# A change to a kernel

A Trainium2 kernel in Tile. Each change is traced through the code before it is run; then its result is given, and at the end why.

## The inputs

From the reference program:

~~~python
D_MODEL = 2048
BATCH = 1
SEQ = 512
DEPTH = 1
N_MIXERS = 3
GRID_W = 64
BRANCH_W = D_MODEL
NORM_EPS = 1e-6
POOL_WINDOWS = (2, 4, 8, 16)
N_POOL_GROUPS = 4
POOL_GROUP_DIM = BRANCH_W // N_POOL_GROUPS
GLA_HEADS = 4
GLA_KEY_W = D_MODEL // 2
GLA_VAL_W = BRANCH_W
GLA_DK = GLA_KEY_W // GLA_HEADS
GLA_DV = GLA_VAL_W // GLA_HEADS
GLA_LOWRANK = 16
GLA_TAU = 16.0
GLA_CHUNK = 64
ATTN_HEAD_DIM = 128
ATTN_HEADS = BRANCH_W // ATTN_HEAD_DIM
ATTN_KV_HEADS = 4
ATTN_GROUP = ATTN_HEADS // ATTN_KV_HEADS
ATTN_Q_W = ATTN_HEADS * ATTN_HEAD_DIM
ATTN_KV_W = ATTN_KV_HEADS * ATTN_HEAD_DIM
ATTN_BLOCK = 128
ROPE_AXIS_DIM = ATTN_HEAD_DIM // 2
ROPE_THETA = 10000.0
HEAD_DIM = 64
A_Q_HEADS = 12
A_KV_HEADS = 4
A_GROUP = A_Q_HEADS // A_KV_HEADS
WINDOW = 128
BLOCK = 128
B_HEADS = 12
C_HEADS = 4
C_HEAD_DIM = 128
MEM_TOKENS = 256
N_BRANCHES = 3
A_WIDTH = A_Q_HEADS * HEAD_DIM
A_KV_WIDTH = A_KV_HEADS * HEAD_DIM
B_WIDTH = B_HEADS * HEAD_DIM
C_WIDTH = C_HEADS * C_HEAD_DIM
def setup_inputs(seed=0):
    out = dict(first_inputs(seed))
    for name, value in second_inputs(seed + 1).items():
        if name != "x":
            out[name + "_2"] = value
    return out
def setup_inputs(seed=0):
    import zlib
    import numpy as np
    out = dict(_drawn_inputs(seed))
    spreads = {}
    factors = {'b_mod': 4.053,
     'pool_scale': 2.941,
     'norm_gain_2': 8.0,
     'mem_norm_gain_2': 8.0,
     'q_gain_a_2': 8.0,
     'k_gain_a_2': 8.0,
     'sinks_a_2': 200.0,
     'q_gain_b_2': 8.0,
     'k_gain_b_2': 8.0,
     'q_gain_c_2': 8.0,
     'k_gain_c_2': 8.0}
    for name, (base, spread) in spreads.items():
        noise = np.random.default_rng([zlib.crc32(name.encode()), seed]).standard_normal(out[name].shape)
        drawn = base * np.exp(spread * noise) if base else spread * noise
        out[name] = __import__('jax').numpy.asarray(drawn.astype(out[name].dtype))
    for name, factor in factors.items():
        out[name] = (out[name] * factor).astype(out[name].dtype)
    return out
~~~

## The kernel

This version passes the check below. Parts that the changes do not touch are left out, as marked.

~~~python
import numpy as np
from contextlib import ExitStack
import concourse.bass as bass
import concourse.tile as tile
from concourse import mybir
F32 = mybir.dt.float32
F32R = mybir.dt.float32r
AF = mybir.ActivationFunctionType
ALU = mybir.AluOpType
AX = mybir.AxisListType
PSUM = bass.MemoryType.PSUM
P = 128
D = 2048
T = 512
NT = T // P
NK = D // P
MEM = 256
EPS = 1e-6
NEG = -1e30
POOL_WINDOWS = (2, 4, 8, 16)
SLOPES = [float(v) for v in np.exp2(np.float32(-8.0) * np.arange(1, 13, dtype=np.float32) / np.float32(12))]
R_BMOD, R_C, R_PS, R_NG, R_MG, R_QA, R_KA, R_QB, R_KB, R_QC, R_KC = 0, 48, 64, 80, 96, 112, 113, 114, 115, 116, 117
NROWS = 118
QA, KA, VA, ZA, QB, KB, VB, ZB, FB, GL = 0, 768, 1024, 1280, 2048, 2816, 3584, 4352, 5120, 6156
class Stream:
    def __init__(self, nc, plan, raw, hl, bufs, ahead):
        self.nc, self.plan, self.hlp = nc, plan, hl
        self.raw, self.bufs, self.out = raw, bufs, 0
        self.ahead = ahead
        self.nd = self.ns = 0
        self.raws, self.ready, self.queue = {}, [], []
        self.gemv = None
        self.more, self.made = None, 0
    def lend(self, pool):
        self.more, self.ahead = pool, self.ahead + 2
    def give_back(self):
        self.more, self.ahead = None, self.ahead - 2
    def _dma(self):
        pool, w, row0, kc, n, segs, key = self.plan[self.nd]
        raw = self.raw.tile([P, 1024], F32, tag="raw", name="raw")
        v = raw[:, : kc * n].rearrange("p (j n) -> p j n", n=n)
        for c0, m, d0 in segs:
            src = w[row0 : row0 + kc * P, c0 : c0 + m].rearrange("(j p) n -> p j n", p=P)
            self.nc.sync.dma_start(v[:, :, d0 : d0 + m], src)
        self.raws[self.nd] = v
        self.out += 1
        self.nd += 1
    def pump(self):
        while self.nd < len(self.plan) and self.out < self.bufs:
            self._dma()
    def _piece(self):
        if not self.queue:
            self.pump()
            if self.ns >= self.nd:
# ... lines 55 to 64 left out
        if key is None:
            kc, n = v.shape[1], v.shape[2]
            hlp = self.more if self.more is not None and self.made % 6 > 3 else self.hlp
            self.made += 1
            hi = hlp.tile([P, 512], F32R, tag="whi", name="whi")
            lo = hlp.tile([P, 512], F32R, tag="wlo", name="wlo")
            h3 = hi[:, : kc * n].rearrange("p (j n) -> p j n", n=n)
            l3 = lo[:, : kc * n].rearrange("p (j n) -> p j n", n=n)
            self.nc.scalar.copy(h3, v)
            self.nc.vector.tensor_tensor(out=l3, in0=v, in1=h3.bitcast(F32), op=ALU.subtract)
# ... lines 75 to 81 left out
    def whole(self):
        self.pump()
        self.ns += 1
        return self.raws.pop(self.ns - 1)
    def done(self):
        self.out -= 1
        self.pump()
    def fill(self, n):
        while len(self.ready) < n and self._piece():
            pass
    def take(self, n=1):
        self.fill(n + self.ahead)
        r, self.ready = self.ready[:n], self.ready[n:]
        return r
def build(tc, nc, x, vecs, bgate, fg, sinks, bforget, w_mod, w_pin, w_grp, w_pout, mem, w_in, w_kv,
          w_ba, w_bb, w_bc, w_out, ident, tri, dmask, rel, csel, edge, out):
    es = ExitStack()
    with es:
        _build(es, tc, nc, x, vecs, bgate, fg, sinks, bforget, w_mod, w_pin, w_grp, w_pout, mem, w_in, w_kv,
               w_ba, w_bb, w_bc, w_out, ident, tri, dmask, rel, csel, edge, out)
def _build(es, tc, nc, x, vecs, bgate, fg, sinks, bforget, w_mod, w_pin, w_grp, w_pout, mem, w_in, w_kv,
           w_ba, w_bb, w_bc, w_out, ident, tri, dmask, rel, csel, edge, out):
    V, S, PE = nc.vector, nc.scalar, nc.tensor
    mult, add, sub, vmax, vmin = ALU.mult, ALU.add, ALU.subtract, ALU.max, ALU.min
    def r32(ap):
        return ap.bitcast(F32)
    plan = []
    def ent(w, kp, segs, n=512, kc=2, pool="S", key=None, row0=None):
        plan.append((pool, w, kp * kc * P if row0 is None else row0, kc, n, segs, key))
# ... lines 111 to 114 left out
    def plan_shift(n):
        for k, c in shifts[:n]:
            ent(w_mod, 0, [(1024 * c, 1024, 0)], n=1024, kc=1, row0=k * P, key=("s", c, k))
        del shifts[:n]
# ... lines 119 to 125 left out
    GRP = {2: {2: (0, 0), 5: (0, 1)}, 3: {2: (1, 0), 5: (1, 1)}, 4: {3: (2, 0), 6: (2, 1)}, 5: {3: (3, 0), 6: (3, 1)}}
    def plan_group(w, segs, n=512, grp={}, gate=None, shift=None):
        for kp in range(8):
            if gate is not None:
                ent(w_mod, kp, [(4096 + 512 * gate, 512, 0)], key=("g", gate, kp))
            ent(w, kp, segs, n=n)
            plan_shift(shift[kp] if shift else 0)
            if kp in grp:
                ent(w_grp, 0, [(0, 512, 0)], row0=512 * grp[kp][0] + 256 * grp[kp][1])
# ... lines 135 to 138 left out
    CG = [(5120, 346), (5466, 346), (5812, 344)]
# ... lines 140 to 147 left out
    BR = [(w_ba, 0, 3), (w_bb, 6, 3), (w_bc, 12, 2)]
    def plan_branch(cg, i):
        w, _, npair = BR[i]
        for kp in range(npair):
            ent(w, kp, [(512 * cg, 512, 0)])
# ... lines 153 to 160 left out
    base = es.enter_context(tc.tile_pool(name="base", bufs=1))
    rawp = es.enter_context(tc.tile_pool(name="rawp", bufs=3))
    hlp = es.enter_context(tc.tile_pool(name="hlp", bufs=4))
    psp = es.enter_context(tc.tile_pool(name="psp", bufs=1, space=PSUM))
    drp = es.enter_context(tc.tile_pool(name="drp", bufs=1, space=bass.MemoryType.DRAM))
    xg_d = drp.tile([T, D], F32, name="xg_d")
    idf = base.tile([P, P], F32, name="idf")
    cols = base.tile([P, NROWS], F32, name="cols")
    gains = base.tile([P, 4], F32, name="gains")
    ones = base.tile([P, P], F32, name="ones")
    csil = base.tile([P, NK], F32, name="csil")
    r12 = base.tile([P, NT], F32, name="r12")
    r1 = base.tile([P, NT], F32, name="r1")
    st2 = base.tile([P, 2, 4, NT], F32, name="st2")
    def bank(tag, name=None):
        return psp.tile([P, 512], F32, tag=tag, name=name or tag)
# ... lines 177 to 179 left out
    def advance(lane=0):
        side = lanes[lane]
        while side:
            try:
                next(side[0][0])
                return
            except StopIteration:
                side.pop(0)
    def step():
        for lane, side in enumerate(lanes):
            if side:
                credit[lane] += side[0][1]
                while side and credit[lane] >= 1:
                    credit[lane] -= 1
                    advance(lane)
    def drain(lane=0):
        while lanes[lane]:
            advance(lane)
    def aside(gen, rate=1.0, lane=0):
        lanes[lane].append((gen, rate))
    def mm(ps, lhsT, rhs, start=False, stop=False):
        PE.matmul(ps, lhsT=lhsT, rhs=rhs, start=start, stop=stop)
    def mm3(ps, sh, sl, mh, ml, start, stop):
        mm(ps, sh, mh, start=start)
        mm(ps, sh, ml)
        mm(ps, sl, mh, stop=stop)
    def tile_steps(banks, k0, one, first, last, evac):
        if last:
            halves = st.take(2)
            hc = halves[0][0].shape[1]
            for b, ps in enumerate(banks):
                for i, (wh, wl) in enumerate(halves):
                    for j in range(hc):
                        one(ps, b, k0 + i * hc + j, wh[:, j, :], wl[:, j, :], first and i + j == 0, i == 1 and j == hc - 1)
                        if (j % 2 or j == hc - 1) and (i == 0 or j < hc - 1):
                            step()
                if evac is not None:
                    evac(b, ps)
                step()
# ... lines 219 to 226 left out
    def chan_tile(banks, k0, ah, al, first, last, evac=None):
        def one(ps, b, k, wh, wl, start, stop):
            c = slice(b * P, (b + 1) * P)
            mm3(ps, wh[:, c], wl[:, c], ah[k], al[k], start, stop)
        tile_steps(banks, k0, one, first, last, evac)
    def tok_tile(banks, k0, ah, al, first, last, n=512, evac=None):
        def one(ps, b, k, wh, wl, start, stop):
            c = slice(b * P, (b + 1) * P)
            mm3(ps[:, :n], ah[k][:, c], al[k][:, c], wh[:, :n], wl[:, :n], start, stop)
        tile_steps(banks, k0, one, first, last, evac)
    def rsqrt(pool, y, ss, inv, n):
        a = pool.tile([P, n], F32, tag="rs_a", name="rs_a", bufs=2)
        t = pool.tile([P, n], F32, tag="rs_t", name="rs_t", bufs=2)
        V.tensor_scalar(out=a, in0=ss, scalar1=inv, scalar2=EPS, op0=mult, op1=add)
        S.activation(t, a, AF.Sqrt)
        V.reciprocal(y, t)
        V.tensor_tensor(out=t, in0=y, in1=y, op=mult)
        V.tensor_tensor(out=t, in0=t, in1=a, op=mult)
        V.tensor_scalar(out=t, in0=t, scalar1=-0.5, scalar2=1.5, op0=mult, op1=add)
        V.tensor_tensor(out=y, in0=y, in1=t, op=mult)
# ... lines 247 to 249 left out
    kvpool = kvp.enter_context(tc.tile_pool(name="kvp", bufs=1))
    mkv = kvpool.tile([P, 2, 1024], F32, name="mkv")
    yhs = ExitStack()
    yhp = yhs.enter_context(tc.tile_pool(name="yhp", bufs=1))
    xq = [yhp.tile([P, 4, T], F32, tag=f"yh{q}", name=f"xq{q}") for q in range(4)]
    xnT = [xq[k // 4][:, k % 4, :] for k in range(NK)]
    st.lend(yhs.enter_context(tc.tile_pool(name="hlx", bufs=2)))
    sacc = [yhp.tile([P, 1024], F32, tag=f"sacc{c}", name=f"sacc{c}") for c in range(2)]
    def shift_part(c, k, v):
        w, v = csil[:, k : k + 1], v[:, 0, :]
        if k == 0:
            V.tensor_scalar(out=sacc[c], in0=v, scalar1=w, scalar2=None, op0=mult)
        else:
            V.scalar_tensor_tensor(out=sacc[c], in0=v, scalar=w, in1=sacc[c], op0=mult, op1=add)
    p0 = ExitStack()
    a0 = p0.enter_context(tc.tile_pool(name="a0", bufs=1))
    mod = Stream(nc, mod_plan, p0.enter_context(tc.tile_pool(name="gp", bufs=9)), None, 9, 0)
    rows = a0.tile([P, P], F32, name="rows")
    def nat(w, i, q, tag):
        t = base.tile([P, T], F32, tag=tag, name="nat")
        nc.sync.dma_start(t, w[i * P : (i + 1) * P, q * T : (q + 1) * T])
        return t
# ... lines 272 to 283 left out
    def next_bank():
        nb[0] += 1
        return bank(S4[nb[0] % 3])
    memt = []
    def mem_pair(cp):
        b = next_bank()
        m = a0.tile([P, 2, MEM], F32, tag="memt", name="memt", bufs=4)
        for c in range(2):
            k = 2 * cp + c
            for i in range(2):
                PE.transpose(b[:, c * MEM + i * P : c * MEM + (i + 1) * P], mems[i][k // 4][:, (k % 4) * P : (k % 4 + 1) * P], idf)
        for c in range(2):
            k = 2 * cp + c
            S.activation(m[:, c, :], b[:, c * MEM : (c + 1) * MEM], AF.Copy, scale=cols[:, R_MG + k : R_MG + k + 1])
            memt.append(m[:, c, :])
    mem_pair(0)
    S.activation(csil, cols[:, R_C : R_C + NK], AF.Silu)
    bsc1 = a0.tile([P, NK], F32, name="bsc1")
    V.tensor_scalar(out=bsc1, in0=cols[:, R_BMOD + 16 : R_BMOD + 32], scalar1=1.0, scalar2=None, op0=add)
    for i, (r, d) in enumerate(((R_QA, 64), (R_QB, 64), (R_QC, 128))):
        V.tensor_scalar(out=gains[:, i : i + 1], in0=cols[:, r : r + 1], scalar1=float(np.float32(d) ** np.float32(-0.5)),
                        scalar2=None, op0=mult)
    mem_pair(1)
    ssq = a0.tile([P, 6, 4], F32, name="ssq")
    ssx = a0.tile([P, 6], F32, name="ssx")
    rx = a0.tile([P, 6], F32, name="rx")
    xts = [[] for _ in range(NT)]
    def squares(ts, i):
        for q, t in enumerate(ts):
            junk = a0.tile([P, T], F32, tag="junk", name="junk")
            S.activation(junk, t, AF.Square, accum_out=ssq[:, i, q : q + 1])
            if q % 2:
                yield
# ... lines 317 to 333 left out
    def mem_scales():
        for i in range(2):
            yield from squares(mems[i], 4 + i)
        V.tensor_reduce(out=ssx[:, 4:6], in_=ssq[:, 4:6, :], axis=AX.X, op=add)
        rsqrt(a0, rx[:, 4:6], ssx[:, 4:6], 1.0 / D, 2)
# ... lines 339 to 342 left out
    def gemv(key, v):
# ... lines 344 to 347 left out
        if j2 == 0:
            accs[g] = [a0.tile([P, 512], F32, tag=f"acc{e}", name="acc", bufs=2) for e in range(2)]
# ... lines 350 to 356 left out
    def col_sums(g):
        for q in range(4):
            for e in range(2):
                mm(colb[:, 4 * g + q : 4 * g + q + 1], accs[g][e][:, q * P : (q + 1) * P], ones[:, 0:1], start=e == 0, stop=e == 1)
    def make_xs(k):
        scl = a0.tile([P, 1], F32, tag="scl", name="scl", bufs=4)
        V.tensor_tensor(out=scl, in0=colb[:, k : k + 1], in1=bsc1[:, k : k + 1], op=add)
        S.activation(xnT[k], xnT[k], AF.Copy, scale=scl)
        S.copy(h_h[k], xnT[k])
    made = [0]
    def modulation():
        for q in range(5):
            for j in range(8):
                if q < 4:
                    mod._piece()
                    yield
                if not q:
                    continue
                if j == 1:
# ... lines 376 to 381 left out
                if 3 <= j < 7:
                    V.tensor_tensor(out=h_l[k - 1], in0=xnT[k - 1], in1=r32(h_h[k - 1]), op=sub)
                    made[0] += 1
                    yield
    st.gemv = mod.gemv = gemv
    mb = [[bank(M4[2 * c]), bank(M4[2 * c + 1])] for c in range(2)]
    def ev_mem(c):
        def ev(i, ps):
            V.tensor_scalar(out=mkv[:, i, c * 512 : (c + 1) * 512], in0=ps, scalar1=rx[:, 4 + i : 5 + i], scalar2=None, op0=mult)
        return ev
    def pace(rate):
        lanes[1][0] = (lanes[1][0][0], rate)
    for kp in range(8):
        if kp < 6:
            mem_pair(kp + 2)
        for c in range(2):
# ... lines 398 to 408 left out
            if i == 12:
                drain()
                pace(0.8)
                h_h.extend(base.tile([P, T], F32R, tag=f"h_h{k}", name=f"h_h{k}") for k in range(NK))
                h_l.extend(base.tile([P, T], F32R, tag=f"h_l{k}", name=f"h_l{k}") for k in range(NK))
# ... lines 414 to 421 left out
    mod.bufs = 9
# ... lines 423 to 434 left out
    yp = ys.enter_context(tc.tile_pool(name="yp", bufs=1))
    yr = [yp.tile([P, T], F32, tag=f"yl{k}", name=f"yr{k}") for k in range(NK)]
    y_h, y_l = [None] * NK, [None] * NK
    p1 = ExitStack()
    a1 = p1.enter_context(tc.tile_pool(name="a1", bufs=1))
    ups = [a1.tile([P, 4, 528], F32, name=f"up{i}") for i in range(2)]
    edg = a1.tile([P, 4, 2, 8], F32, name="edg")
# ... lines 442 to 445 left out
    def evac_u(g):
        def ev(b, ps):
            S.copy(ups[g % 2][:, b, 8:520], ps)
        return ev
    def pooled(i, cp, ph, pl):
# ... lines 451 to 453 left out
        while span < w:
            n = T + w - 2 * span
            t = a1.tile([P, 2, 528], F32, tag=f"tr{span % 3}", name="tr", bufs=1)
# ... lines 457 to 462 left out
        V.tensor_tensor(out=src[:, :, :hw], in0=src[:, :, :hw], in1=e0, op=mult)
# ... lines 464 to 466 left out
        praw = a1.tile([P, 2, T], F32, tag="praw", name="praw")
        V.scalar_tensor_tensor(out=praw, in0=src[:, :, :T], scalar=1.0 / w, in1=up[:, :, 8:520], op0=mult, op1=sub)
        yield
        S.copy(ph, praw)
        yield
        V.tensor_tensor(out=pl, in0=praw, in1=r32(ph), op=sub)
        yield
    grp_banks = {}
    def new_pool(i, cp):
        ph = a1.tile([P, 2, T], F32R, tag="ph", name="ph")
        pl = a1.tile([P, 2, T], F32R, tag="pl", name="pl")
        aside(pooled(i, cp, ph, pl), 0.5)
        return [ph[:, c, :] for c in range(2)], [pl[:, c, :] for c in range(2)]
    def grp_tile(i, cp, pool):
        drain()
        if cp == 0:
            grp_banks[i] = [bank(t) for t in S4]
        chan_tile(grp_banks[i], 0, pool[0], pool[1], cp == 0, cp == 1)
    def grp_out(i):
        for ct in range(4):
            k = 4 * i + ct
            S.activation(yr[k], grp_banks[i][ct], AF.Copy, scale=cols[:, R_PS + k : R_PS + k + 1])
            yield
    def evac_g(g):
        yh = yhp.tile([P, 4, T], F32R, tag=f"yh{g}", name=f"y_h{g}")
        sgs = []
        def ev(b, ps):
            if b % 2 == 0:
                two = yhp.tile([P, 2, T], F32, tag=f"sacc{b // 2}", name="sg")
                sgs.extend((two[:, 0, :], two[:, 1, :]))
            S.activation(sgs[b], ps, AF.Silu)
            if b == 3:
                aside(y_out(), 0.3)
        def y_out():
            for b in range(5):
# ... lines 502 to 505 left out
                if b:
                    y_l[k - 1] = yp.tile([P, T], F32R, tag=f"yl{k - 1}", name=f"y_l{k - 1}")
                    V.tensor_tensor(out=y_l[k - 1], in0=sgs[b - 1], in1=r32(y_h[k - 1]), op=sub)
                if b < 4:
                    yield
# ... lines 511 to 514 left out
    def pool_loop(evac, grp={}, before=None):
        banks = [bank(t) for t in M4]
        for kp in range(8):
            if before is not None:
                before(kp)
            chan_tile(banks, 2 * kp, h_h, h_l, kp == 0, kp == 7, evac=evac)
# ... lines 521 to 525 left out
                if (i, cp) != (3, 1):
                    pool[0] = new_pool(i + cp, 1 - cp)
    shf = a1.tile([P, NK], F32, name="shf")
    shifted = [0]
    def add_shift():
        for k in range(NK + 1):
            if k < NK:
                S.activation(xnT[k], xnT[k], AF.Identity, bias=shf[:, k : k + 1])
                S.copy(h_h[k], xnT[k])
            if k:
                V.tensor_tensor(out=h_l[k - 1], in0=xnT[k - 1], in1=r32(h_h[k - 1]), op=sub)
                shifted[0] += 1
            yield
    gacc = {}
    def gate_part(cg, kp, v):
        if kp == 0:
            gacc[cg] = yp.tile([P, 512], F32, tag="gacc", name="gacc", bufs=2)
        for j in range(2):
            k = 2 * kp + j
            if k == 0:
                V.tensor_scalar(out=gacc[cg], in0=v[:, j, :], scalar1=csil[:, k : k + 1], scalar2=None, op0=mult)
            else:
                V.scalar_tensor_tensor(out=gacc[cg], in0=v[:, j, :], scalar=csil[:, k : k + 1], in1=gacc[cg], op0=mult, op1=add)
    more["g"] = gate_part
    for b in range(4):
        evac_u(0)(b, ub[b])
    for b in range(3):
        evac_u(1)(b, u1[b])
    pool[0] = new_pool(0, 0)
    ub = [bank("s3")]
    for r in range(2):
        chan_tile(ub, 8 * r, h_h, h_l, r == 0, r == 1, evac=lambda b, ps: evac_u(1)(3, ps))
    def begin_shift(kp):
        if kp < 7:
            return
        drain()
        sb = bank("s3", "shb")
        for k in range(NK):
            mm(sb[:, k : k + 1], sacc[k // 8][:, (k % 8) * P : (k % 8 + 1) * P], ones[:, 0:1], start=True, stop=True)
        V.tensor_tensor(out=shf, in0=sb[:, 0:NK], in1=cols[:, R_BMOD : R_BMOD + NK], op=add)
        aside(add_shift(), 0.5, 1)
    pool_loop(evac_u(2), grp=GRP[2])
    def after_shift(kp):
        while shifted[0] <= 2 * kp + 1:
            advance(1)
    pool_loop(evac_u(3), grp=GRP[3], before=begin_shift)
    pool_loop(evac_g(0), grp=GRP[4], before=after_shift)
    for g in range(1, 4):
        pool_loop(evac_g(g), grp=GRP.get(4 + g, {}))
    pob = [bank(t) for t in M4]
    for kp in range(6):
        tok_tile(pob, 2 * kp, y_h, y_l, kp == 0, False)
    drain()
    p1.close()
    p2 = ExitStack()
    a2 = p2.enter_context(tc.tile_pool(name="a2", bufs=1))
    fgr = a2.tile([P, D], F32, name="fgr")
    nc.sync.dma_start(fgr, fg.partition_broadcast(P))
    bgr = a2.tile([P, D], F32, name="bgr")
    nc.sync.dma_start(bgr, bgate.partition_broadcast(P))
    def new_x(cg, ts, xrs, xgs):
        for tt in range(NT + 1):
            if tt < NT:
                V.tensor_tensor(out=xrs[tt], in0=ts[tt], in1=xrs[tt], op=add)
                xgs.append(a2.tile([P, 512], F32, tag=f"xg{tt}", name="xg"))
                V.tensor_tensor(out=xgs[tt], in0=xrs[tt], in1=fgr[:, cg * 512 : (cg + 1) * 512], op=mult)
            if tt:
                S.activation(ts[tt - 1], xrs[tt - 1], AF.Square, accum_out=st2[:, 0, cg, tt - 1 : tt])
                S.activation(ts[tt - 1], xgs[tt - 1], AF.Square, accum_out=st2[:, 1, cg, tt - 1 : tt])
            yield
    def transp_hn(cg, xgs):
        yield
        yield
        for ct in range(4):
            k = 4 * cg + ct
            b = bank(S4[ct])
            for tt in range(NT):
                PE.transpose(b[:, tt * P : (tt + 1) * P], xgs[tt][:, ct * P : (ct + 1) * P], idf)
            g = cols[:, R_NG + k : R_NG + k + 1]
            S.activation(h_h[k], b, AF.Copy, scale=g)
            V.scalar_tensor_tensor(out=h_l[k], in0=b, scalar=g, in1=r32(h_h[k]), op0=mult, op1=sub)
            yield
        for tt in range(NT):
            nc.sync.dma_start(xg_d[tt * P : (tt + 1) * P, cg * 512 : (cg + 1) * 512], xgs[tt])
    def row_scales():
        ssum = a2.tile([P, 2, NT], F32, name="ssum")
        for q in range(2):
            V.tensor_tensor(out=ssum[:, q, :], in0=st2[:, q, 0, :], in1=st2[:, q, 1, :], op=add)
            for cg in (2, 3):
                V.tensor_tensor(out=ssum[:, q, :], in0=ssum[:, q, :], in1=st2[:, q, cg, :], op=add)
        rsqrt(a2, r1, ssum[:, 0, :], 1.0 / D, NT)
        V.tensor_tensor(out=ssum[:, 1, :], in0=ssum[:, 1, :], in1=r1, op=mult)
        V.tensor_tensor(out=ssum[:, 1, :], in0=ssum[:, 1, :], in1=r1, op=mult)
        rsqrt(a2, r12, ssum[:, 1, :], 1.0 / D, NT)
        V.tensor_tensor(out=r12, in0=r12, in1=r1, op=mult)
        yield
    for cg in range(4):
        banks = [bank(t) for t in M4] if cg else pob
        xrs = []
        xgs = []
        grow = a2.tile([P, 512], F32, tag="grow", name="grow", bufs=2)
        ts = []
        def ev(tt, ps, cg=cg, grow=grow, ts=ts, xrs=xrs, xgs=xgs):
            t = a2.tile([P, 512], F32, tag=f"t{tt}", name="t")
            V.tensor_tensor(out=t, in0=ps, in1=grow, op=mult)
            ts.append(t)
            if tt == NT - 1:
                aside(new_x(cg, ts, xrs, xgs), 0.3)
        for kp in range(0 if cg else 6, 8):
            if cg == 3 and kp == 4:
                st.give_back()
            if kp == 6:
                drain()
                for tt in range(NT):
                    if tt % 2 == 0:
                        two = yhp.tile([P, 2, T], F32, tag=f"sacc{tt // 2}", name="xr")
                    xr = two[:, tt % 2, :]
                    nc.sync.dma_start(xr, x[tt * P : (tt + 1) * P, cg * 512 : (cg + 1) * 512])
                    xrs.append(xr)
            if kp == 7:
                gp = bank("s3", "gps")
                mm(gp, ones, gacc[cg], start=True, stop=True)
                V.tensor_tensor(out=grow, in0=gp, in1=bgr[:, cg * 512 : (cg + 1) * 512], op=add)
            tok_tile(banks, 2 * kp, y_h, y_l, kp == 0, kp == 7, evac=ev)
        aside(transp_hn(cg, xgs), 0.3)
    aside(row_scales(), 0.25)
    c0, n0 = CG[0]
    cb = [bank(t) for t in M4]
    for kp in range(6):
        tok_tile(cb, 2 * kp, h_h, h_l, kp == 0, False, n=n0)
    drain()
    p2.close()
    ys.close()
    yhs.close()
    us = ExitStack()
    uraw_p = us.enter_context(tc.tile_pool(name="uraw", bufs=1))
    ur = [uraw_p.tile([P, T], F32, tag=f"ur{k}", name=f"ur{k}") for k in range(NK)]
    p3 = ExitStack()
    a3 = p3.enter_context(tc.tile_pool(name="a3", bufs=1))
    idr = a3.tile([P, P], F32R, name="idr")
    S.copy(idr, idf)
    dmf = a3.tile([P, P], F32, name="dmf")
    nc.sync.dma_start(dmf, dmask)
    dmr = a3.tile([P, P], F32R, name="dmr")
    S.copy(dmr, dmf)
    rels = a3.tile([P, 256], F32, name="rels")
    nc.sync.dma_start(rels, rel)
    csl = a3.tile([P, 12], F32, name="csl")
    nc.sync.dma_start(csl, csel)
    snk = a3.tile([P, 12], F32, name="snk")
    nc.sync.dma_start(snk, sinks.partition_broadcast(P))
    bfg = a3.tile([P, 12], F32, name="bfg")
    nc.sync.dma_start(bfg, bforget.partition_broadcast(P))
    def new_qk():
        return a3.tile([P, NT, 524], F32, tag="qk", name="qk")
    def new_vz():
        return a3.tile([P, NT, 512], F32, tag="vz", name="vz")
    def scaled(i, dst, src, tt):
        if i % 2:
            S.activation(dst, src, AF.Copy, scale=r12[:, tt : tt + 1])
        else:
            V.tensor_scalar(out=dst, in0=src, scalar1=r12[:, tt : tt + 1], scalar2=None, op0=mult)
    def head_norm(t, c0, nh, d, k0=None, kdup=None, beside=()):
        w = nh * d
        nt = t.shape[1]
        ss = a3.tile([P, nt, nh], F32, tag="hss", name="hss", bufs=2)
        rr = a3.tile([P, nt, nh], F32, tag="hrr", name="hrr", bufs=2)
        for tt in range(nt):
            sq = a3.tile([P, 512], F32, tag="sq", name="sq")
            S.activation(sq[:, :w], t[:, tt, c0 : c0 + w], AF.Square)
            V.tensor_reduce(out=ss[:, tt, :], in_=sq[:, :w].rearrange("p (h d) -> p h d", d=d), axis=AX.X, op=add)
            next(beside, None) if beside else None
            yield
        fl = lambda q: q.rearrange("p a b -> p (a b)")
        rsqrt(a3, fl(rr), fl(ss), 1.0 / d, nt * nh)
        yield
        for tt in range(nt):
            nq = nh if kdup is None else k0
            v = t[:, tt, c0 : c0 + nq * d].rearrange("p (h d) -> p h d", d=d)
            V.tensor_tensor(out=v, in0=v, in1=rr[:, tt, :nq].unsqueeze(2).to_broadcast([P, nq, d]), op=mult)
            if kdup is not None:
                nk = nh - k0
                kv = t[:, tt, c0 + nq * d : c0 + w].rearrange("p (h d) -> p h d", d=d)
                for e in range(2):
                    V.tensor_tensor(out=kdup[tt][:, :, e, :], in0=kv, in1=rr[:, tt, k0:].unsqueeze(2).to_broadcast([P, nk, d]), op=mult)
            yield
    nside = [0]
    def transp_split(srcs, hi, lo, gain):
        b = bank(S4[2 + nside[0] % 2])
        nside[0] += 1
        for i, s in enumerate(srcs):
            PE.transpose(b[:, i * P : (i + 1) * P], s, idf)
        n = len(srcs) * P
        S.activation(hi, b[:, :n], AF.Copy, scale=gain)
        V.scalar_tensor_tensor(out=lo, in0=b[:, :n], scalar=gain, in1=r32(hi), op0=mult, op1=sub)
    def transp_stack(srcs, outs, gain, keys):
        b = bank(S4[2 + nside[0] % 2])
        nside[0] += 1
        for i, s in enumerate(srcs):
            PE.transpose(b[:, i * P : (i + 1) * P], s, idf)
        for e in range(2):
            r, o = slice(64 * e, 64 * e + 64), slice(64 - 64 * e, 128 - 64 * e)
            hi = outs[e][0]
            S.activation(hi[r, :], b[r, :], AF.Copy, scale=gain[r, :])
            if keys:
                S.activation(hi[o, :], b[r, :], AF.Copy, scale=gain[r, :])
            for w in ((r, o) if keys else (o,)):
                V.scalar_tensor_tensor(out=outs[e][1][w, :], in0=b[r, :], scalar=gain[r, :], in1=r32(hi[r, :]), op0=mult, op1=sub)
            if e or keys:
                yield
    qk12 = a3.tile([P, 12, T], F32R, name="qk12")
    qkh, qkl = qk12[:, 0:6, :], qk12[:, 6:12, :]
    vhl = a3.tile([P, 2048], F32R, name="vhl")
    mov = a3.tile([P, T], F32R, name="mov")
    ct2 = a3.tile([P, T], F32R, name="ct2")
    def forget(qk):
        lf = a3.tile([P, 512], F32, tag="pt", name="lf", bufs=2).rearrange("p (t h) -> p t h", t=NT)
        trs = a3.tile([P, T], F32, tag="sq", name="trs")
        nc.sync.dma_start(trs, tri)
        V.memset(lf, 0.0)
        xl = a3.tile([P, NT, 12], F32, name="xl")
        el = a3.tile([P, NT, 12], F32, name="el")
        V.tensor_tensor(out=xl, in0=qk[:, :, 0:12], in1=bfg.unsqueeze(1).to_broadcast([P, NT, 12]), op=add)
        S.activation(el, xl, AF.Abs)
        S.activation(el, el, AF.Exp, scale=-1.0)
        wl = a3.tile([P, NT, 12], F32, name="wl")
        fl = a3.tile([P, NT, 12], F32, name="fl")
        V.tensor_scalar(out=wl, in0=el, scalar1=1.0, scalar2=None, op0=add)
        V.scalar_tensor_tensor(out=fl, in0=wl, scalar=-1.0, in1=el, op0=add, op1=sub)
        S.activation(el, wl, AF.Ln)
        yield
        yield
        V.reciprocal(wl, wl)
        V.tensor_tensor(out=fl, in0=fl, in1=wl, op=mult)
        V.tensor_tensor(out=el, in0=el, in1=fl, op=sub)
        V.scalar_tensor_tensor(out=lf[:, :, 0:12], in0=xl, scalar=0.0, in1=el, op0=vmin, op1=sub)
        for q in (32, 64, 96):
            V.tensor_copy(lf[:, :, q : q + 12], lf[:, :, 0:12])
        yield
        yield
        yield
        b = bank("s0")
        for tt in range(NT):
            mm(b[:, tt * P :], lf[:, tt, :], trs[:, : T - tt * P], start=tt == 0, stop=tt == NT - 1)
        yield
        V.memset(r32(mov), 1.0)
        V.memset(r32(ct2), 1.0)
        S.copy(mov[0:64, :], b[0:64, :])
        V.tensor_tensor(out=mov[32:64, :], in0=b[32:64, :], in1=r32(mov[32:64, :]), op=sub)
        S.copy(ct2[64:128, :], b[64:128, :])
        V.tensor_tensor(out=ct2[96:128, :], in0=b[96:128, :], in1=r32(ct2[96:128, :]), op=sub)
        yield
    def split_v(srcs, dst, d):
        for i, s in enumerate(srcs):
            dv = dst[i]
            S.copy(dv[:, :, :d], s)
            V.tensor_tensor(out=dv[:, :, d:], in0=s, in1=r32(dv[:, :, :d]), op=sub)
            yield
    def attend(kind, unit, qk, vz):
        d = 128 if kind == "C" else 64
        nh = {"A": 6, "B": 4, "C": 4}[kind]
        h0 = unit * nh
        def silu_z():
            z = vz[:, :, zoff : zoff + nh * d]
            S.activation(z, z, AF.Silu)
            t = a3.tile([P, 1], F32, tag="tab", name="tab", bufs=2)
            S.activation(t, ones[:, 0:1], AF.Exp)
        hs = {}
        def head_state(h):
            if h not in hs:
                s = {}
                s["nm"] = a3.tile([P, NT], F32, tag="nm", name="nm", bufs=3)
                s["den"] = a3.tile([P, NT], F32, tag="den", name="den", bufs=3)
                if kind == "B" and "cs" not in s:
                    s["cs"] = a3.tile([P, T], F32R, tag="cst", name="cst", bufs=2)
                    S.activation(s["cs"], r32(ct2), AF.Copy, scale=csl[:, h0 + h : h0 + h + 1])
                hs[h] = s
            return hs[h]
        head_state(0)
        if kind == "C":
            vv = vhl.rearrange("p (m h e) -> p m h e", m=2, h=4)
            zoff = 0
            silu_z()
            yield from head_norm(qk, 12, 4, 128, beside=split_v([mkv[:, m, 512:].rearrange("p (h e) -> p h e", e=128) for m in range(2)], [vv[:, m] for m in range(2)], 128))
            for h in range(4):
                transp_split([qk[:, tt, 12 + h * P : 12 + (h + 1) * P] for tt in range(NT)], qkh[:, h, :], qkl[:, h, :], gains[:, 2:3])
                yield
        elif kind == "A":
            kd = [mkv[:, tt // 2, 512 + 256 * (tt % 2) : 768 + 256 * (tt % 2)].rearrange("p (j e d) -> p j e d", j=2, e=2) for tt in range(NT)]
            vv = vhl[:, :1024].rearrange("p (t h e) -> p t h e", t=NT, h=2)
            zoff = 128
            silu_z()
            yield from head_norm(qk, 0, 8, 64, k0=6, kdup=kd, beside=split_v([vz[:, tt, :128].rearrange("p (h e) -> p h e", e=64) for tt in range(NT)], [vv[:, tt] for tt in range(NT)], 64))
            for h in range(3):
                outs = [(qk12[:, 2 * h + e, :],) * 2 for e in range(2)]
                yield from transp_stack([qk[:, tt, h * P : (h + 1) * P] for tt in range(NT)], outs, gains[:, 0:1], False)
            for j in range(2):
                transp_split([kd[tt][:, j].rearrange("p a b -> p (a b)") for tt in range(NT)], qk12[:, 6 + 2 * j, :], qk12[:, 7 + 2 * j, :],
                             cols[:, R_KA : R_KA + 1])
                yield
        else:
            vv = vhl.rearrange("p (t h e) -> p t h e", t=NT, h=4)
            zoff = 256
            silu_z()
            yield from head_norm(qk, 0, 8, 64, beside=split_v([vz[:, tt, :256].rearrange("p (h e) -> p h e", e=64) for tt in range(NT)], [vv[:, tt] for tt in range(NT)], 64))
            for h in range(4):
                hd = [2 * (h % 2) + e for e in range(2)]
                outs = [(qk12[:, 4 + i, :], qk12[:, 8 + i, :]) if h > 1 else (qk12[:, i, :],) * 2 for i in hd]
                g = gains[:, 1:2] if h < 2 else cols[:, R_KB : R_KB + 1]
                yield from transp_stack([qk[:, tt, h * P : (h + 1) * P] for tt in range(NT)], outs, g, h > 1)
        z = vz[:, :, zoff : zoff + nh * d]
        parts = {"A": [[(0, 0, 128), (1, 128, 256)], [(2, 0, 256), (3, 256, 256)]],
                 "B": [[(0, 0, 128), (1, 128, 256)], [(2, 0, 384)], [(3, 0, 512)]],
                 "C": [[(0, 0, 256), (1, 256, 256)], [(2, 0, 256), (3, 256, 256)]]}[kind]
        items = [(h, segs) for h in range(nh) for segs in parts]
        its = {}
        def release(h):
            s = hs[h]
            if kind == "C":
                os_[0] = a3.tile([P, T], F32, tag="os", name="os")
                S.copy(os_[0], s["o"])
                return
            if h % 2 == 0:
                os_[0] = a3.tile([P, T], F32, tag="os", name="os")
            here, there = slice(64 * (h % 2), 64 * (h % 2) + 64), slice(64 - 64 * (h % 2), 128 - 64 * (h % 2))
            S.copy(os_[0][here, :], s["o"][there, :])
            V.tensor_tensor(out=os_[0][here, :], in0=s["o"][here, :], in1=os_[0][here, :], op=add)
        def finish(h):
            s = hs.pop(h)
            if kind == "A":
                se = a3.tile([P, NT], F32, tag="se", name="se", bufs=2)
                S.activation(se, s["nm"], AF.Exp, bias=snk[:, h0 + h : h0 + h + 1])
                V.tensor_tensor(out=s["den"], in0=s["den"], in1=se, op=add)
            V.reciprocal(s["den"], s["den"])
            if kind == "C" or h % 2 == 0:
                un_[0] = a3.tile([P, NT, P], F32, tag="un", name="un")
            u = un_[0] if kind == "C" else un_[0][:, :, 64 * (h % 2) : 64 * (h % 2) + 64]
            V.tensor_tensor(out=u, in0=z[:, :, h * d : (h + 1) * d], in1=s["den"].unsqueeze(2).to_broadcast([P, NT, d]), op=mult)
            if kind == "C":
                pend.append([un_[0], 12 + h, 0, os_[0]])
            elif h % 2:
                pend.append([un_[0], {"A": 3 * unit, "B": 6 + 2 * unit}[kind] + h // 2, 0, os_[0]])
        def s0(e):
            h, segs = items[e]
            s = head_state(h)
            b = bank(S4[e % 2])
            if kind == "A":
                kh, kl = qk12[:, 6 + 2 * (h // 3), :], qk12[:, 7 + 2 * (h // 3), :]
            elif kind == "B":
                kh, kl = qk12[:, 4 + h, :], qk12[:, 8 + h, :]
            for qt, c0, n in segs:
                qs, bb = slice(qt * P, (qt + 1) * P), b[:, c0 : c0 + n]
                k0 = max(qt - 1, 0) * P if kind == "A" else 0
                ks = slice(k0, k0 + n)
                if kind == "C":
                    mm3(bb, qkh[:, h, qs], qkl[:, h, qs], kch[:, h, ks], kcl[:, h, ks], True, True)
                else:
                    mm(bb, qk12[:, h, qs], kh[:, ks], start=True)
                    mm(bb, qk12[:, h, qs], kl[:, ks], stop=kind != "B")
                if kind == "B":
                    mm(bb, s["cs"][:, qs], mov[:, :n])
                    mm(b[:, c0 + n - P : c0 + n], idr, dmr, stop=True)
            if segs[0][0] == 0 and h + 1 < nh:
                head_state(h + 1)
            pt = a3.tile([P, 512], F32, tag="pt", name="pt", bufs=2)
            its[e] = pt
            q0, nq = segs[0][0], len(segs)
            same = all(g[2] == segs[0][2] for g in segs)
            groups = [(q0, nq, 0, segs[0][2])] if same else [(qt, 1, c0, n) for qt, c0, n in segs]
            for qt, m, c0, n in groups:
                v = b[:, c0 : c0 + m * n].rearrange("p (m n) -> p m n", n=n)
                if kind == "A":
                    w = pt[:, c0 : c0 + m * n].rearrange("p (m n) -> p m n", n=n)
                    V.scalar_tensor_tensor(out=w, in0=rels[:, 256 - n :].unsqueeze(1).to_broadcast([P, m, n]), scalar=SLOPES[h0 + h],
                                           in1=v, op0=mult, op1=add)
                    V.tensor_reduce(out=s["nm"][:, qt : qt + m], in_=w, axis=AX.X, op=vmax)
                else:
                    V.tensor_reduce(out=s["nm"][:, qt : qt + m], in_=v, axis=AX.X, op=vmax, negate=True)
            if kind == "A":
                nm = s["nm"][:, q0 : q0 + nq]
                V.tensor_scalar(out=nm, in0=nm, scalar1=snk[:, h0 + h : h0 + h + 1], scalar2=-1.0, op0=vmax, op1=mult)
            for qt, c0, n in segs:
                S.activation(pt[:, c0 : c0 + n], (pt if kind == "A" else b)[:, c0 : c0 + n], AF.Exp, bias=s["nm"][:, qt : qt + 1],
                             accum_out=s["den"][:, qt : qt + 1])
        first = (lambda k: k) if kind != "C" else (lambda k: 0)
        wide = {"A": lambda k: min(2, NT - k), "B": lambda k: NT - k, "C": lambda k: NT}[kind]
        nk = 2 if kind == "C" else NT
        off = [P * sum(wide(i) for i in range(k)) for k in range(nk + 1)]
        def s2(e):
            h, segs = items[e]
            pt = its.pop(e)
            b = bank("s2")
            s = hs[h]
            if segs[0][0] == 0:
                s["ph"] = a3.tile([P, 1280], F32R, tag="pth", name="pth")
                s["pl"] = a3.tile([P, 1280], F32R, tag="ptl", name="ptl")
            blocks = sorted((k, qt, c0 + i * P) for qt, c0, n in segs for i in range(n // P)
                            for k in [i + (max(qt - 1, 0) if kind == "A" else 0)])
            runs = []
            for x, (k, qt, c) in enumerate(blocks):
                PE.transpose(b[:, x * P : (x + 1) * P], pt[:, c : c + P], idf)
                to = off[k] + (qt - first(k)) * P
                if runs and runs[-1][1] + runs[-1][2] * P == to:
                    runs[-1][2] += 1
                else:
                    runs.append([x, to, 1])
            todo = []
            while runs:
                x, to, m = runs.pop(0)
                reg = 1
                step_ = runs[0][1] - to if runs else 0
                while runs and runs[0][2] == m and runs[0][1] == to + reg * step_ and kind == "C":
                    runs.pop(0)
                    reg += 1
                todo.append((x, to, m, reg, step_))
            for x, to, m, reg, st_ in todo:
                src = b[:, x * P : (x + m * reg) * P]
                for i, t in enumerate((s["ph"], s["pl"])):
                    if reg > 1:
                        dst = t[:, : reg * st_].rearrange("p (r c) -> p r c", r=reg)[:, :, to : to + m * P]
                        sv = src.rearrange("p (r c) -> p r c", r=reg)
                        hv = s["ph"][:, : reg * st_].rearrange("p (r c) -> p r c", r=reg)[:, :, to : to + m * P]
                    else:
                        dst, sv, hv = t[:, to : to + m * P], src, s["ph"][:, to : to + m * P]
                    if i == 0:
                        S.copy(dst, sv)
                    else:
                        V.tensor_tensor(out=dst, in0=sv, in1=r32(hv), op=sub)
        def s4(e):
            h, segs = items[e]
            if segs[-1][0] != NT - 1:
                return
            s = hs[h]
            o = s["o"] = bank("s3")
            order = (0, 2, 1, 3) if kind == "A" else range(nk)
            for x, k in enumerate(order):
                q0 = first(k) * P
                ob = o[:, q0 : q0 + wide(k) * P]
                ph, pl = s["ph"][:, off[k] : off[k + 1]], s["pl"][:, off[k] : off[k + 1]]
                st_, sp_ = x == 0, x == nk - 1
                if kind == "C":
                    mm3(ob, vv[:, k, h, :128], vv[:, k, h, 128:], ph, pl, st_, sp_)
                else:
                    v = vv[:, k, h // 3 if kind == "A" else h, :]
                    mm(ob, v, ph, start=st_)
                    mm(ob, v, pl, stop=sp_)
            later.append(h)
        un_, os_ = [None], [None]
        pend, later = [], []
        def flush(e, force=False):
            for q in pend:
                q[2] += 1
            if pend and (force or pend[0][2] > 0):
                un, chunk, _, os = pend.pop(0)
                b = bank(S4[(e + 1) % 2])
                for tt in range(NT):
                    PE.transpose(b[:, tt * P : (tt + 1) * P], un[:, tt, :], idf)
                V.tensor_tensor(out=ur[chunk], in0=b, in1=os, op=mult)
        ne = len(items)
        for e in range(ne + 2):
            for h in later:
                release(h)
            if e < ne:
                s0(e)
            flush(e)
            while later:
                finish(later.pop(0))
            yield
            if e >= 2:
                s4(e - 2)
            if 1 <= e <= ne:
                s2(e - 1)
            yield
        for h in later:
            release(h)
            finish(h)
        yield
        yield
        while pend:
            flush(0, True)
# ... lines 1006 to 1008 left out
    def mem_keys():
        yield from head_norm(mkv, 0, 4, 128)
        for h in range(4):
            transp_split([mkv[:, m, h * P : (h + 1) * P] for m in range(2)], kch[:, h, :], kcl[:, h, :], cols[:, R_KC : R_KC + 1])
            yield
    qk, vz = new_qk(), new_vz()
    def ev0(tt, ps):
        scaled(tt, qk[:, tt, 0:346], ps[:, :346], tt)
    def ev1(tt, ps):
        scaled(tt, qk[:, tt, 346:524], ps[:, :178], tt)
        scaled(tt + 1, vz[:, tt, 0:168], ps[:, 178:346], tt)
    def ev2(tt, ps):
        scaled(tt, vz[:, tt, 168:512], ps[:, :344], tt)
    rrow = mkv[:, 0, :T]
    def r_row():
        dg = a3.tile([P, 512], F32, tag="pt", name="dg", bufs=2)
        for tt in range(NT):
            V.tensor_scalar(out=dg[:, tt * P : (tt + 1) * P], in0=idf, scalar1=r12[:, tt : tt + 1], scalar2=None, op0=mult)
        yield
        yield
        b = bank("s1")
        mm(b, ones, dg, start=True, stop=True)
        S.copy(rrow, b)
        yield
    def proj(dst, last):
        banks = [bank(t) for t in M4]
        def ev(tt, ps):
            scaled(tt, dst[:, tt, 0:512], ps, tt)
        for kp in range(8):
            if last and kp == 7:
                drain()
            tok_tile(banks, 2 * kp, h_h, h_l, kp == 0, kp == 7, evac=ev)
# ... lines 1041 to 1059 left out
    def split_u():
        for k in list(range(12, 16)) + list(range(12)):
            S.copy(u_h[k], ur[k])
            V.tensor_tensor(out=u_l[k], in0=ur[k], in1=r32(u_h[k]), op=sub)
            yield
    gt = {}
    yt = {}
    nbk = [0]
    def set_banks():
        nbk[0] += 1
        return [bank(t) for t in (S4 if nbk[0] > 2 and nbk[0] % 2 else M4)]
    def new_g(i, ct):
        if i == 1:
            return a4.tile([P, T], F32, tag=f"g{ct}", name="g")
        return uraw_p.tile([P, T], F32, tag=f"gx{ct}" if i == 0 else f"ur{12 + ct}", name="g")
    def logits(cg, i):
        nonlocal a4
        banks = set_banks()
        def ev(ct, ps):
            g = new_g(i, ct)
            gt[i, ct] = g
            V.tensor_tensor(out=g, in0=ps, in1=rrow, op=mult)
            S.activation(g, g, AF.Sigmoid)
        for kp in range(8):
            if cg == 0 and i == 1 and kp == 7:
                drain()
                p3.close()
                a4 = p4.enter_context(tc.tile_pool(name="a4", bufs=1))
                u_h.extend(a4.tile([P, T], F32R, name=f"u_h{k}") for k in range(NK))
                u_l.extend(a4.tile([P, T], F32R, name=f"u_l{k}") for k in range(NK))
                aside(split_u(), 0.4)
            chan_tile(banks, 2 * kp, h_h, h_l, kp == 0, kp == 7, evac=ev)
    def branch(cg, i):
        banks = set_banks()
        _, k0, npair = BR[i]
        def ev(ct, ps):
            g = gt[i, ct]
            if i == 0:
                y = g if cg == 3 else uraw_p.tile([P, T], F32, tag=f"ur{4 * cg + ct}", name="yraw")
                V.tensor_tensor(out=y, in0=ps, in1=g, op=mult)
                yt[4 * cg + ct] = y
            else:
                y = yt[4 * cg + ct]
                V.tensor_tensor(out=g, in0=ps, in1=g, op=mult)
                V.tensor_tensor(out=y, in0=y, in1=g, op=add)
        for kp in range(npair):
            chan_tile(banks, k0 + 2 * kp, u_h, u_l, kp == 0, kp == npair - 1, evac=ev)
    def split_ys(ks):
        for k in ks:
            S.copy(h_h[k], yt[k])
            V.tensor_tensor(out=h_l[k], in0=yt[k], in1=r32(h_h[k]), op=sub)
            yield
    a4 = None
# ... lines 1113 to 1130 left out
        def ev(tt, ps, cg=cg, xs=xs):
            n = 512 if (cg, tt) != (3, NT - 1) else 256
            for c in range(0, 512, n):
                xv, o = xs[tt][:, c : c + n], cg * 512 + c
                V.scalar_tensor_tensor(out=xv, in0=xv, scalar=r1[:, tt : tt + 1], in1=ps[:, c : c + n], op0=mult, op1=add)
                nc.sync.dma_start(out[tt * P : (tt + 1) * P, o : o + n], xv)
# ... lines 1137 to 1175 left out
def kernel(**inputs):
    import concourse.bacc as bacc
    from concourse.bass_utils import run_bass_kernel_spmd
    nc = bacc.Bacc("TRN2", target_bir_lowering=False, num_devices=1, dynamic_dma_scratch_size=1024)
    arrays = {k: np.ascontiguousarray(a) for k, a in host_arrays(inputs).items()}
    aps = {k: nc.dram_tensor(k, a.shape, mybir.dt.from_np(a.dtype), kind="ExternalInput").ap() for k, a in arrays.items()}
    o = nc.dram_tensor("out_0_dram", (T, D), F32, kind="ExternalOutput").ap()
    with tile.TileContext(nc) as tc:
        with tc.manual_schedule():
            build(tc, nc, out=o, **aps)
    r = run_bass_kernel_spmd(nc, [arrays], core_ids=[0])
    return r.results[0]["out_0_dram"].reshape(1, T, D)
~~~

## The check

Each version is built for the chip and then run in the instruction-level simulator with its race detector on. The run must end, and the outputs must be finite and agree with the reference within bounds. A version can fail by a data race, a semaphore race, a deadlock, NaN or inf, wrong values, a read of memory that it has not written, or a refusal by the build. The simulator fills memory that was never written with NaN and refuses most reads of bytes that still belong to an earlier tile. Tile gives a tile its slot at its first write; tiles of one tag take their slots in the order in which the code first writes them, while other ready work may be reordered; a deadlock over slots is found when the kernel is built. The race detector takes semaphore waits and drains, with what follows from them, as order. Queue order serves between TensorE's matmuls and transposes, except in the row-tile case below; on another engine it does not order a compute instruction's write after an earlier compute instruction's read, whatever the distance. It also counts as data races, when nothing orders them, two engines on one PSUM bank and 32-partition quadrant, reads included; two matmuls from different row tiles of one tiling mode into one bank and quadrant; and two Pool instructions in which different Q7 cores both read or both write the same 16 partitions, the cores being counted from each operand's start partition. A wait on an engine's compute instruction covers its earlier compute instructions. Most reads of SBUF or PSUM bytes last written under another tensor's name are refused, padding included.

## Change 1, to the kernel above

~~~diff
--- before.py
+++ after.py
@@ -723,16 +723,23 @@
         nside[0] += 1
         for i, s in enumerate(srcs):
             PE.transpose(b[:, i * P : (i + 1) * P], s, idf)
+        if nside[0] % 2 or not both:
+            both[:] = [a3.tile([P, 1280], F32R, tag=t, name=t) for t in ("pth", "ptl")]
+        c = slice(512 * (nside[0] % 2 == 0), 512 * (nside[0] % 2 == 0) + 512)
+        hi, lo = both[0][:, c], both[1][:, c]
+        S.activation(hi, b, AF.Copy, scale=gain)
+        V.scalar_tensor_tensor(out=lo, in0=b, scalar=gain, in1=r32(hi), op0=mult, op1=sub)
         for e in range(2):
             r, o = slice(64 * e, 64 * e + 64), slice(64 - 64 * e, 128 - 64 * e)
-            hi = outs[e][0]
-            S.activation(hi[r, :], b[r, :], AF.Copy, scale=gain[r, :])
             if keys:
-                S.activation(hi[o, :], b[r, :], AF.Copy, scale=gain[r, :])
-            for w in ((r, o) if keys else (o,)):
-                V.scalar_tensor_tensor(out=outs[e][1][w, :], in0=b[r, :], scalar=gain[r, :], in1=r32(hi[r, :]), op0=mult, op1=sub)
-            if e or keys:
-                yield
+                for w in (r, o):
+                    nc.gpsimd.dma_start(outs[e][0][w, :], hi[r, :])
+                    nc.gpsimd.dma_start(outs[e][1][w, :], lo[r, :])
+            else:
+                nc.gpsimd.dma_start(outs[e][0][r, :], hi[r, :])
+                nc.gpsimd.dma_start(outs[e][0][o, :], lo[r, :])
+        yield
+    both = []
     qk12 = a3.tile([P, 12, T], F32R, name="qk12")
     qkh, qkl = qk12[:, 0:6, :], qk12[:, 6:12, :]
     vhl = a3.tile([P, 2048], F32R, name="vhl")
~~~

### Trace

1. The diff in order.
   - `transp_stack` gains a test on `nside[0] % 2 or not both`, which allocates two [128,1280] F32R tiles from `a3` under tags `"pth"` and `"ptl"`.
   - It selects `c`, columns 0:512 or 512:1024. It writes `hi` by ScalarE and `lo` by VectorE over all 128 partitions from bank `b` (tag s2 or s3).
   - The per-half ScalarE and VectorE writes into `outs` are replaced by `nc.gpsimd.dma_start` copies of 64 partitions by 512 columns.
   - The yields become one per call. `both = []` is made once in `_build`, beside `qk12`.

2. Values, for the first call with `keys` False.
   - Before, `outs[e][0][r]` received the high part of `b[r]`, and `outs[e][1][o]`, the same view, received the low part. Now `outs[e][0][r, :] <- hi[r, :]` and `outs[e][0][o, :] <- lo[r, :]`.
   - For e=0 that is partitions 0:64 high and 64:128 low; for e=1 the halves swap.
   - With `keys` True, both halves of each output get `hi[r]` and `lo[r]`, as before.
   - `gain` is a [128,1] column, and partition r still takes gain[r]. The mapping matches.

3. Operands. ScalarE reads PSUM and writes SBUF. VectorE has one PSUM tensor, an SBUF pointer scalar and one SBUF tensor, so only one tensor input comes from PSUM. The DMAs touch SBUF only, with partitions in dim 0. The Trainium skill ties casting DMAs to the GpSimd queue and counts a float32r destination as a cast; these are on that queue. The operands are legal.

4. Do the DMA reads order with the later matmuls in `s0` and with reuse of `pth`? All views are of Tile tiles (`qk12`, `both[0]`, `both[1]`), so the accesses are tracked and semaphores come from Tile. Ordinary ordering holds as long as the slots can be granted.

5. Slots: who else uses `"pth"` and `"ptl"`? In `s2`: `s["ph"] = a3.tile([P, 1280], F32R, tag="pth", name="pth")`, likewise `ptl`, once per head at the first segment. `a3` has `bufs=1` and neither call overrides it, so each tag has exactly one slot. Every tile of the tag must be finished with before the next is first written.

6. When does `both` take a new tile? After `nside[0] += 1`, an odd count allocates and uses 0:512. An even count reuses the tiles in `both` and writes 512:1024. `both` is never emptied between units. So the question is whether a unit can begin its first `transp_stack` on an even count, with `both` left from an earlier unit.

7. Increments per generator, from the printed lines.
   - `mem_keys`: `for h in range(4)` with `transp_split`, 4.
   - Kind C: 4 `transp_split`.
   - Kind A: `for h in range(3)` with `transp_stack`, then `for j in range(2)` with `transp_split`, 5.
   - Kind B: `for h in range(4)` with `transp_stack`, 4.
   - A has 12 heads and `nh` 6, so two units. B has 12 heads and `nh` 4, three units. C is one unit.

8. The order in which units are queued is partly left out. The first projected columns, 5120 on, fill `qk` with 12 forget columns and C's queries, so C comes first. The parity does not need the rest: everything but A adds 4.

9. First A unit, taking it right after `mem_keys` and C with count 8.
   - Call h=0: count 9, odd, new tile T1, columns 0:512.
   - h=1: count 10, even, T1 columns 512:1024.
   - h=2: count 11, odd, new T2, columns 0:512. T1 can be released after its DMAs.
   - Two splits: counts 12 and 13.
   - Any B unit before it adds 4 and starts odd (9, 10, 11, 12), which pairs cleanly, so the start parity is the same.

10. The first A unit's attention then runs. For items 0 to 11, `s2` for each of heads 0 to 5 allocates a new `pth` and `ptl`, writes it with `S.copy(dst, sv)` and `V.tensor_tensor`, and `s4` reads it. Head 0's tile H0 is the next writer of the tag after T2. It needs T2 released.

11. The next unit with `transp_stack`, whether the second A or a B, starts its first call at count 14: even. `not both` is False, since `both` holds T2. So no allocation occurs: `hi, lo = both[0][:, c], both[1][:, c]` with c = 512:1024 of T2. `S.activation(hi, b, ...)`, the VectorE write and the DMA reads are further accesses to T2.

12. What does that do to T2's life? A tile's release depends on all its accessors, and T2 now has accessors in the second unit. H0, written in the first unit, waits for the single slot. That slot is freed only after the second unit's DMAs from T2. Can those run ahead of H0?
    - The ScalarE write to T2 reads a transpose in an s2 or s3 bank. Those tags have one slot each (`psp` has `bufs=1`), first written in code order.
    - The s2 bank of the first unit's item 0 is released only by the copies into H0. Every later s2 bank queues behind it.
    - The s3 banks of `s4` read `s["ph"]`, that is H0.
    - So the second unit's transpose waits on H0, and H0 waits on the second unit. That is a closed cycle.

13. Could the order of units avoid it? There are two A units, so at least one further `transp_stack` user follows the first A. Only odd increments elsewhere could restore parity. Printed callers of `nside` are the two transposers, `mem_keys` and `attend`; another in the left-out lines cannot be ruled out, but nothing printed suggests one.

14. Remaining places. If T2 were merely overwritten rather than tracked, its columns 512:1024 would be bytes of head tiles; but slots are granted at first write with releases on all accessors, so the cycle comes at the build. `dynamic_dma_scratch_size=1024` may be tight for GpSimd descriptors; the Trainium skill does not say how that size maps to these DMAs. The reduced yields leave only pacing changed.

15. Weighing. The data mapping, engines and tracked order hold. The parity of `nside` does not: A's five increments leave the next stacking unit on an even count, reusing tiles whose only slot was already claimed by head tiles. This occurs on every schedule and is found while slots are assigned, ahead of any simulated race or value error. The forecast is a deadlock over the `pth` and `ptl` slots.

Verdict before the run: it deadlocks (chance of passing: 6 in 100).

### Result

The version deadlocked.

~~~text
DeadlockException: Deadlock detected!
Tile raw_7508 (needed by I-7509, InstDMACopy from kernel.py::44) is waiting for a slot of tag 'raw' (without tag= or offset=, a tile's tag is its name) of pool 'rawp' (bufs=3); all of that tag's slots are held by raw_7315, raw_7377, raw_7454.
Tile pth_7497 (needed by I-7502, InstTensorCopy from kernel.py::958) is waiting for a slot of tag 'pth' (without tag= or offset=, a tile's tag is its name) of pool 'a3' (bufs=1); all of that tag's slots are held by pth_7388.
Tile s2_7545 (needed by I-7546, InstMatmult from kernel.py::933) is waiting for a slot of tag 's2' (without tag= or offset=, a tile's tag is its name) of pool 'psp' (bufs=1); all of that tag's slots are held by s2_7496.
If the tiles on a line above must be live at the same time, raise bufs= for their tag or give some of them another tag.
  line 1190, in kernel: with tile.TileContext(nc) as tc:
~~~

## Trying a fix

Step 12 of the trace found this cycle: pth_7388 fits T2 and pth_7497 the head tile awaiting its copy at 958. The copy would free s2_7496, for which s2_7545 waits. The stacking pair must be dropped before head tiles take its tags, whatever parity `nside` has.

~~~diff
--- before.py
+++ after.py
@@ -845,4 +845,5 @@
                  "B": [[(0, 0, 128), (1, 128, 256)], [(2, 0, 384)], [(3, 0, 512)]],
                  "C": [[(0, 0, 256), (1, 256, 256)], [(2, 0, 256), (3, 256, 256)]]}[kind]
+        both.clear()
         items = [(h, segs) for h in range(nh) for segs in parts]
         its = {}
~~~

Clearing `both` after a unit's last stacking call leaves T2 no later accessor, so its slot frees after its copies. A unit starting on an even count takes a new pair, uses columns 512:1024, and the next odd call takes another; every column read was written. No space is added. What remains is risk hidden by the deadlock: the GpSimd copies into `qk12` and the small descriptor scratch. Passing is likelier than not. Chance of passing: 75 in 100.

The patched version passed the check.

The pass confirms that dropping the pair before a unit's head tiles cures the fault, and for the check it clears the GpSimd copies and the descriptor scratch (the patched version was not run on a chip). It gives up some sharing: a B unit that starts even takes three pairs, not two. "The copy would free `s2_7496`" is too short: the subtractions that follow read that bank too.

## Why change 1 failed

A tile's slot is freed after its last accessor, and `a3` gives `pth` and `ptl` one slot each. The last access to a pair kept across calls must therefore be able to run before a head tile of the same tag is first written; here that access waited, through the single PSUM slots, for the head tile itself. Before the change `transp_stack` wrote straight into `qk12`, and each of these tiles served a single head, so none outlived its unit.

On a chip. The build stops while the instructions are being ordered, so no program exists and nothing reaches a chip.

The trace in hindsight. Steps 7, 9 and 11 decided it: five increments for A, the pair taken at an odd count, reuse at an even one. Step 12 closed the cycle. The starting count of 8 in step 9 and the unit order in step 8 rest partly on left-out lines, as does the content of `S4`, used in steps 1 and 12. Step 13 left room for an unseen caller of `nside`; the deadlock settles that doubt in favour of the cycle, though the message names no unit. The failing run shows nothing of the value mapping of step 2 or the descriptor-scratch doubt of step 14. The patched version keeps the same DMA copies and passed, so for the check the mapping is right and the scratch is enough.

To carry over. When a change keeps a tile of a single-slot tag across calls and chooses reuse by a shared counter, count the increments of every caller per unit, and check that no unit leaves behind a tile that a later unit reads or writes after another user of the tag has asked for the slot, where that later access can run only once that user has run.
